# A change to a kernel

A Trainium2 kernel in raw Bass. Each change is traced through the code before it is run; then its result is given, and at the end why.

## The inputs

From the reference program:

~~~python
D_MODEL = 1024
BATCH = 1
SEQ = 256
DEPTH = 2
N_MEM = 256
RMS_EPS = 1e-6
N_SUBNORMS = 6
ML_HEADS = 4
ML_QK_DIM = D_MODEL // 2 // ML_HEADS
ML_V_DIM = D_MODEL // ML_HEADS
ML_CHUNK = 64
ML_GATE_CAP = 15.0
ML_IN_WIDTH = 2 * ML_HEADS * ML_QK_DIM + 2 * D_MODEL + 2 * ML_HEADS
SB_HEADS = 16
SB_HEAD_DIM = D_MODEL // SB_HEADS
SB_BLOCK = 128
XA_HEADS = 4
XA_HEAD_DIM = D_MODEL // XA_HEADS
D_FF = -(-8 * D_MODEL // (3 * 256)) * 256
N_ML_LAYERS = (DEPTH + 1) // 2
N_SB_LAYERS = DEPTH // 2
DEPTH_2 = 1
CHUNK = 64
Q_BLOCK = 128
EPS = 1e-6
HG_HEADS = 4
HG_DK = 128
HG_DV = 128
HG_WIDTH = HG_HEADS * HG_DK
FOX_HEADS = 8
FOX_DH = 64
FOX_WIDTH = FOX_HEADS * FOX_DH
MEM_HEADS = 4
MEM_DH = 128
MEM_WIDTH = MEM_HEADS * MEM_DH
N_BRANCH = 3
D_FF_2 = 2816
CONV_W = 3
IN_SPLITS = (HG_WIDTH, HG_WIDTH, HG_WIDTH, HG_WIDTH,
             FOX_WIDTH, FOX_WIDTH, FOX_WIDTH, FOX_HEADS,
             MEM_WIDTH, N_BRANCH * D_MODEL)
_drawn_inputs = setup_inputs
def setup_inputs(seed=0):
    out = dict(first_inputs(seed))
    for name, value in second_inputs(seed + 1).items():
        if name != "x":
            out[name + "_2"] = value
    return out
def setup_inputs(seed=0):
    import zlib
    import numpy as np
    out = dict(_drawn_inputs(seed))
    spreads = {}
    factors = {'ml_head_gain': 2.983,
     'mem_2': 2.677,
     'norm_mix_g_2': 8.0,
     'norm_mem_g_2': 8.0,
     'hgrn_lb_logits_2': 8.0,
     'hgrn_norm_g_2': 8.0,
     'fox_f_bias_2': 8.0,
     'fox_q_norm_g_2': 8.0,
     'fox_k_norm_g_2': 8.0,
     'mem_q_norm_g_2': 8.0,
     'mem_k_norm_g_2': 8.0,
     'norm_ffn_g_2': 8.0,
     'ffn_conv_b_2': 27.442}
    for name, (base, spread) in spreads.items():
        noise = np.random.default_rng([zlib.crc32(name.encode()), seed]).standard_normal(out[name].shape)
        drawn = base * np.exp(spread * noise) if base else spread * noise
        out[name] = __import__('jax').numpy.asarray(drawn.astype(out[name].dtype))
    for name, factor in factors.items():
        out[name] = (out[name] * factor).astype(out[name].dtype)
    return out
~~~

## The kernel

This version passes the check below. Parts that the changes do not touch are left out, as marked.

~~~python
from contextlib import ExitStack
import concourse.bass as bass
from concourse import mybir
ALU = mybir.AluOpType
ACT = mybir.ActivationFunctionType
AX = mybir.AxisListType
F32 = mybir.dt.float32
BF16 = mybir.dt.bfloat16
F32R = mybir.dt.float32r
U8 = mybir.dt.uint8
EPS = 1e-6
BIG = -1.0e30
D = 1024
NT = 2
FF = 2816
FT = FF // 128
NJ = FT // 2
# ... lines 18 to 26 stand in the diff
row_in2 row_in3 row_in4 row_in5 sb_a sb_c sb_hi sb_k sb_ln sb_lo sb_q sb_t sb_v sb_w sb_z sbv_act sbv_dve
tm_first w_first w_hi w_lo w_raw0 w_raw1 w_raw2 w_used x_in0 x_in1 xe xm xo xo_hi xp xq xs xt xv xw ya_hi
ya_lo yb_hi yb_lo z_T z_hi z_lo
"""
# ... lines 31 to 39 stand in the diff
        ("f_u", 1), ("f_min", 1), ("f_c", 1), ("f_ng", 1), ("fv_dve", 1), ("f_gq", 1), ("f_cc", 1), ("mq_dve", 1)),
        "heads_T": (("ya_T", 4), ("fqT_T", 4), ("fkT_T", 4), ("mkT_T", 4), ("mqT_T", 4)),
        "heads_a": (("fqT_a", 2), ("fkT_a", 2), ("mkT_a", 2), ("mqT_a", 2)),
        "heads_d": (("fqT_d", 2), ("fkT_d", 2), ("mkT_d", 2), ("mqT_d", 2)),
        "heads_n": (("fq_n", 2), ("fk_n", 2), ("mq_n", 2), ("mk_n", 2)),
}
class Piece:
    def __init__(self, n, of, raw, hi, lo):
        self.n, self.of, self.raw, self.hi, self.lo = n, of, raw, hi, lo
class Chunk:
    def __init__(self, n, src, view, pieces, tm_no, cut):
        self.n, self.src, self.view, self.pieces, self.tm_no, self.cut = n, src, view, pieces, tm_no, cut
        self.end = pieces[-1].n + 1
class Rows:
    def __init__(self, h, l, sem, need):
        self.h, self.l, self.sem, self.need, self.met = h, l, sem, need, 0
class Tiles:
    def __init__(self, tiles):
        self.tiles = tiles
    def __getitem__(self, i):
        return self.tiles[i[1]][:, i[2]]
def build_program(nc, I, out):
    ctx = ExitStack()
    with ctx:
        def sb(name, shape, dt=F32):
            return ctx.enter_context(nc.sbuf_tensor(name, shape, dt))
        ps = ctx.enter_context(nc.psum_tensor("ps", [128, 8, 512], F32))
        raw = sb("raw", [128, NRAW, 2048])
        whi = sb("whi", [128, NSP, 1024], F32R)
        wlo = sb("wlo", [128, NSP, 1024], F32R)
        xr = sb("xr", [128, NT, D])
        xn = sb("xn", [128, NT, D])
# ... lines 72 to 75 left out
        ident = sb("ident", [128, 128])
        identb = sb("identb", [128, 128], BF16)
        mInc = sb("mInc", [128, 128], BF16)
        mStr = sb("mStr", [128, 128], BF16)
        mRow = sb("mRow", [128, 128], BF16)
        selr = sb("selr", [128, 8], F32R)
        lvl = sb("lvl", [128, 8, 128], U8)
        onesf = sb("onesf", [128, 256])
        gcol = sb("gcol", [128, 240])
        mhalf = sb("mhalf", [128, 8])
# ... lines 86 to 91 stand in the diff
        def rr(off, k):
            return RR[:, off:off + 256 * k].rearrange("p (k t) -> p k t", t=256)
        taken = [0]
# ... lines 95 to 100 left out
        XTh, XTl, memTh, memTl = rr(0, 8), rr(2048, 8), rr(4096, 8), rr(6144, 8)
# ... lines 102 to 109 left out
        def two(x):
            return x.rearrange("p (a c) -> p a c", a=2)
# ... lines 112 to 115 left out
        def gain1(l, i):
            return gcol[:, l * 48 + i * 8:l * 48 + i * 8 + 8]
# ... lines 118 to 123 left out
        pieces = []
# ... lines 125 to 217 left out
        def end(name):
            return C[name].end
        S = {}
        for name in NAMES.split():
            S[name] = ctx.enter_context(nc.semaphore(name))
        before = {}
# ... lines 224 to 228 left out
        def at(name, n):
            return S[name], before.get(name, 0) + n
        n_st = [stats(1) for _ in range(8)]
        half_sq = [(stat(1), stat(1)) for _ in range(NT)]
# ... lines 233 to 238 left out
        junk, b15, acol, emc, fcc, gq8 = stat(8), stat(2), stat(16), stat(16), stat(16), stat(1)
        den_st = [(stat(4), stat(4), stat(4)) for _ in range(NT)]
        lb_mx, lb_e, lb_sum, lb, oml = stat(4), stat(8), stat(4), stat(4), stat(4)
        q3 = reg(0, 1024).rearrange("p (h t) -> p h t", h=4)
        k3 = reg(1024, 1024).rearrange("p (h t) -> p h t", h=4)
        V4 = reg(2048, 2064).rearrange("p (t h d) -> p t h d", t=2, h=4)
        DP = reg(4112, 1536).rearrange("p (h c) -> p h c", h=4)
        og = reg(5648, 2048).rearrange("p (t d) -> p t d", t=2)
        sq = reg(9488, 512)
        rows = reg(7696, 1792).rearrange("p (n t) -> p n t", t=256)
        ig, fg, spc, av, mv_, dv = (rows[0:4, i, :] for i in range(6))
# ... lines 250 to 253 left out
        f_prod = [reg(1024 + 512 * i, 512) for i in range(2)]
# ... lines 255 to 269 left out
        hi = reg(6656, 1024).rearrange("p (t d) -> p t d", t=2)
# ... lines 271 to 292 left out
        def half_bank(k, banks):
            return banks[k // 4 * 2 + k % 2], k % 4 // 2
        def up_banks(f, j):
            return (0, 2) if f == 2 and j == 0 else (4, 6)
        def tensor_program(pe):
            def fm(name, X, bank):
                for i in range(2):
                    fm_piece(name, X, bank, i)
# ... lines 301 to 316 stand in the diff
                pe.wait_ge(S["w_lo"], p.n + 1)
                for k in range(8):
                    if X.met <= k:
                        pe.wait_ge(X.sem, X.need[k])
                        X.met = k + 1
                    for part in ("hi", "lo") if k == 0 else ("lo", "hi"):
                        if part == "hi":
                            m = pe.matmul(two(ps[:, bank, :]), p.hi[:, k, :], XT2[:, k, :, :], start=k == 0, stop=k == 7)
# ... lines 325 to 327 left out
            def first_hi(n, t, after):
                r = slice(128 * t, 128 * t + 128)
                for k in range(8):
                    if after:
                        pe.wait_ge(S["n_lo"], 56 + 8 * t + k + 1)
                    for i in n:
                        p = first[i]
                        if not t and k == 0:
                            pe.wait_ge(S["w_hi"], p.n + 1)
# ... lines 337 to 369 left out
            def gate_rows(name, X, bank, m, n):
                p, = C[name].pieces
                pe.wait_ge(S["w_lo"], p.n + 1)
# ... lines 373 to 379 left out
            def turn(src, nk, sem, need, banks, done, own=False):
                for t in range(NT):
                    pe.wait_ge(*at(sem, need[t]))
                    for k in range(nk):
                        b, half = (banks[k], 0) if own else half_bank(k, banks)
                        m = pe.transpose(ps[:, b, 256 * half + 128 * t:256 * half + 128 * t + 128],
                                         src[:, t, 128 * k:128 * k + 128], ident[:, :])
# ... lines 387 to 393 stand in the diff
            def keys(l, j, bank, M):
                fm(f"K{l}_{j}", M, bank)
            def values(l, j, half, M, banks=(6, 7)):
                tm(f"V{l}_{j}{half}", M, 4 * (half == "b"), 8, banks)
            def out_chunk(name, i, X, second=None):
                tm(f"{name}{i}", X, 4 * (i // 2), 8, (i % 2, 2 + i % 2), second)
# ... lines 400 to 457 left out
            def feed_forward(f, X):
# ... lines 459 to 491 left out
                for j in range(NJ):
                    if f == 2 and j == 0:
                        continue
                    if j >= 1:
                        pe.wait_ge(S["f_gate"], NJ * f + j)
                    for i, p in enumerate(C[f"g{f}_{j}"].pieces):
                        wide(p, X, 4 + i)
                    if j >= 1:
                        pe.wait_ge(S["f_up"], NJ * f + j)
                    elif f == 0:
                        pe.wait_ge(S["K_dve"], 4)
# ... lines 503 to 505 left out
                    for i, p in enumerate(C[f"u{f}_{j}"].pieces):
                        wide(p, X, 6 + i)
                    if j >= 2:
                        down(j - 2)
                down(NJ - 2)
                down(NJ - 1)
# ... lines 512 to 521 stand in the diff
            fm("mlk1", X, 0)
            pe.wait_ge(*at("mlq1", 1))
            tm("mlv0a", X, 0, 8, (1, 2), ("ml_fg", 1))
            tm("mlv0b", X, 4, 8, (1, 2))
            pe.wait_ge(*at("ml_a", 1))
            pe.wait_ge(*at("ml_d", 1))
            for t in range(NT):
                pe.transpose(ps[:, 4, 8 * t:8 * t + 4], av[:, 128 * t:128 * t + 128], ident[0:4, 0:4])
# ... lines 530 to 534 left out
            pe.wait_ge(*at("ml_ng", 1))
            for h in (1, 2, 3, 0):
                b = 4 + h
                if h == 0:
                    pe.wait_ge(*at("mlk0", 1))
# ... lines 540 to 545 left out
                pe.matmul(ps[:, b, 256:384], sel, lg[:, 128:256], start=False, stop=True,
                          skip_group_check=True).then_inc(S["ml_log"], 1)
# ... lines 548 to 640 left out
            def sb_values(p):
# ... lines 642 to 648 left out
                for h in range(2):
                    o = ps[64 * h:64 * h + 64, 3 if p < 6 else 4, :]
                    d = 128 * p + 64 * h
                    pe.matmul(o[:, c:c + 256], Vs[:, 0, d:d + 64], Aw[p % 2][:, h, 0:256], start=True, stop=False,
                              skip_group_check=True)
# ... lines 654 to 753 left out
            def level(j, i):
                n = 128 if i == 7 else 64
                b0 = 4 + 2 * (j % 2)
                if i == 7:
                    pe.wait_ge(*at("h_k", 1))
                    pe.wait_ge(S["h_q"], 2)
                    pair = [(k8[:, g, :], q8[:, g, :]) for g in range(8)]
                else:
# ... lines 762 to 769 left out
                    pair = [(g, late(g, 1 << i)) for g in g8]
# ... lines 771 to 852 left out
            def fox_values(g):
                pe.wait_ge(S["fx_pa"], 2 * g + 2)
                pe.wait_ge(S["fx_pd"], 2 * g + 2)
                for h4 in range(4):
                    h, c = 4 * g + h4, 256 * (h4 // 2)
                    o = ps[64 * (h % 2):64 * (h % 2) + 64, 4, :]
                    pe.matmul(o[:, c:c + 256], fv[:, 0, 64 * h:64 * h + 64], PTf[:, h4, 0:256], start=True, stop=False,
                              skip_group_check=True)
# ... lines 861 to 944 left out
            Xm = Rows(XTh, XTl, S["mT_lo"], [k + 1 for k in range(8)])
            out_chunk("mo", 0, Xm)
            turn(mg[:, :, 512:1024], 4, "mg", (7, 8), (4, 5, 6, 7), "mT_T", own=True)
            pe.wait_ge(S["mt"], 7)
            out_chunk("mo", 1, Xm, ("mt", 8))
            tm_tile("mo2", Xm, 4, 8, 0, 0)
# ... lines 951 to 957 stand in the diff
                                 ident[:, :]).then_inc(S["n_T"], 1)
            tm_piece("mo3", Xm, 4, 8, 3, 1, 0).then_inc(S["w_used"], 1)
            tile_rows(0)
            tm_piece("mo3", Xm, 4, 8, 3, 1, 1).then_inc(S["w_used"], 1)
            pe.wait_ge(S["mo_add"], 2)
            first = C["g2_0"].pieces + C["u2_0"].pieces
# ... lines 964 to 973 left out
        def scalar_program(act):
            made = [0]
            own = [0]
            def hi_to(n):
                while made[0] < min(n, len(pieces)):
                    p = pieces[made[0]]
                    if p.n == 0:
                        act.wait_ge(S["w_first"], 16)
                    elif p.n == 1 or pieces[p.n - 1].of != p.of:
                        act.wait_ge(S[f"w_raw{p.of % NRAW}"], 16 * (p.of // NRAW + 1))
                    if p.n >= NSP:
                        act.wait_ge(S["w_used"], p.n - NSP + 1)
                    act.activation(p.hi, p.raw, ACT.Copy).then_inc(S["w_hi"], 1)
                    made[0] += 1
            def past(name):
                hi_to(end(name) + NSP)
            def step(i):
                own[0] += 1
                i.then_inc(S["act_step"], 1)
                return own[0]
            def squares(no):
                for t in range(NT):
                    if no == 0:
                        act.wait_ge(S[f"x_in{t}"], 16)
                    else:
                        act.wait_ge(S["resid"], 2 * no - 1 + t)
                    act.activation(xn[:, t, :], xr[:, t, :], ACT.Square, accum_out=n_st[no][t][0]).then_inc(S["n_sq"], 1)
            def mem_squares(i):
# ... lines 1002 to 1009 stand in the diff
                        act.wait_ge(S["n_lo"], 8 * no + k - 1)
                    act.activation(XTh[:, k, :], ps[:, b, 256 * half:256 * half + 256], ACT.Copy,
                                   scale=g[:, k:k + 1]).then_inc(S["n_hi"], 1)
            def mem_hi(i, part, g):
                for k in range(4):
                    b, half = half_bank(k, (6, 7))
# ... lines 1016 to 1018 left out
                    act.activation(memTh[:, 4 * part + k, :], ps[:, b, 256 * half:256 * half + 256], ACT.Copy,
                                   scale=g[:, 4 * part + k:4 * part + k + 1]).then_inc(S["m_hi"], 1)
            def post_squares(i, first, second):
                for t in range(NT):
                    sem, v = (first, second)[t]
                    act.wait_ge(*at(sem, v))
                    act.activation(heads(xn[:, t, :], 2), ps[:, 2 * t:2 * t + 2, :], ACT.Square,
                                   accum_out=pa_st[i][t][0]).then_inc(S["pa_sq"], 1)
# ... lines 1027 to 1036 stand in the diff
                for t in range(NT):
                    e = act.activation(P_of[l][h % 3][:, t, :], ps[:, 4 + h % 2, 256 * t:256 * t + 256], ACT.Exp,
                                       bias=ns[:, t:t + 1], scale=scale, accum_out=sm[:, t:t + 1])
                e.then_inc(S["xe"], 1)
            def weights(l, h):
                act.wait_ge(S["xw"], 4 * l + h + 1)
                act.activation(PT_of[l][h % 2], two(ps[:, 6, :]), ACT.Copy).then_inc(S["xt"], 1)
            def outputs(l, h, nk, dst):
                act.wait_ge(S["xv"], 4 * l + h + 1)
                act.activation(dst[:, h * nk:h * nk + nk, :].rearrange("p a t -> p (a t)"), ps[:, 7, 0:256 * nk],
                               ACT.Copy).then_inc(S["xo_hi"], 1)
# ... lines 1048 to 1062 left out
            def feed_forward(f):
                def hidden(j):
# ... lines 1065 to 1070 left out
                    for i in range(2):
                        k = 2 * j + i
                        c = act.activation(two(tmp)[:, i, :], two(f_sum[j % 2])[:, i, :], ACT.Identity,
                                           scale=taps(2, k), bias=taps(3, k))
                    c.then_inc(S["f_tap2"], 1)
                def conv_gelu(j):
                    tmp = f_tmp[j % 2]
                    act.wait_ge(S["f_conv"], j + 1)
                    act.activation(tmp, tmp, ACT.Gelu).then_inc(S["f_act"], 1)
                for j in range(NJ):
# ... lines 1081 to 1085 left out
                    act.wait_ge(S["f_prod"], NJ * f + j + 1)
                    if j >= 3:
                        act.wait_ge(S["w_used"], end(f"d{f}_{j - 3}"))
                    act.activation(Hr[j % 3][:, 0:2, :].rearrange("p a t -> p (a t)"), f_prod[j % 2],
                                   ACT.Copy).then_inc(S["f_hi"], 1)
                    if j >= 2:
                        past(f"d{f}_{j - 2}")
                past(f"d{f}_{NJ - 2}")
            act.dma_start(grows[0:96, 0, :], I["norm_gains"].rearrange("l i (k p) -> (l i k) p", p=128)).then_inc(S["g1_in"], 16)
            act.dma_start(gb[0:4, 0:1], I["ml_b_gate"][:, 0:4].rearrange("o p -> p o")).then_inc(S["gb_in"], 16)
# ... lines 1096 to 1122 stand in the diff
            act.activation(emc, acol, ACT.Exp).then_inc(S["ml_em"], 1)
            for n, h in enumerate((1, 2, 3, 0)):
                act.wait_ge(S["ml_log"], n + 1)
# ... lines 1126 to 1147 stand in the diff
                    if t or h:
                        act.wait_ge(S["h_sq"], 4 * t + h)
                    act.activation(sq[:, 0:256], heads(xn[:, t, :], 4)[:, h, :], ACT.Square,
                                   accum_out=h_st[t][0][:, h:h + 1]).then_inc(S["h_sq"], 1)
# ... lines 1152 to 1155 left out
            act.activation(Kx[:, 2:4, :], two(ps[:, 1, :]), ACT.Copy).then_inc(S["K_act"], 1)
# ... lines 1157 to 1159 left out
            for k in range(8):
# ... lines 1161 to 1164 left out
                act.activation(XTh[:, k, :], ps[:, b, 256 * half:256 * half + 256], ACT.Copy,
                               scale=g[:, k:k + 1]).then_inc(S["z_hi"], 1)
# ... lines 1167 to 1198 left out
            def sb_q(c):
                past(f"sbq{c}")
                act.wait_ge(S["w_used"], end(f"sbq{c}"))
                act.activation(qT[:, 2 * c:2 * c + 2, :], two(ps[:, (0, 2, 0, 2)[c], :]), ACT.Copy,
                               scale=0.125).then_inc(S["sb_q"], 1)
# ... lines 1204 to 1377 left out
            def gate(i, banks):
# ... lines 1379 to 1434 left out
            def tile_hi(t, g, tiles=range(8)):
                for k in tiles:
                    b, half = half_bank(k, (4, 5, 6, 7))
                    n, o = 56 + 8 * t + k, 256 * half + 128 * t
                    act.wait_ge(S["n_T"], n + (1 if half else 3))
                    if half:
                        act.wait_ge(S["n_lo"], n - 1)
                    act.activation(XTh[:, k, 128 * t:128 * t + 128], ps[:, b, o:o + 128], ACT.Copy,
                                   scale=g[:, k:k + 1]).then_inc(S["n_hi"], 1)
# ... lines 1444 to 1452 left out
            act.wait_ge(S["gains"], 3)
            feed_forward(2)
        def vector_program(dve):
            made = [0]
            own = [0]
# ... lines 1458 to 1468 stand in the diff
            def step(i):
                own[0] += 1
                i.then_inc(S["dve_step"], 1)
                return own[0]
            def gain_columns(i):
                n, o, b = ((96, 0, 6), (53, 96, 6), (88, 149, 4))[i]
                dve.wait_ge(S["gains_T"], i + 1)
                dve.tensor_copy(gcol[:, o:o + n], ps[:, b, 0:n]).then_inc(S["gains"], 1)
            def normed(no, tiles=range(NT)):
                for t in tiles:
                    dve.wait_ge(S["n_r"], 2 * no + t + 1)
                    dve.tensor_scalar(xn[:, t, :], xr[:, t, :], n_st[no][t][2], None, ALU.mult).then_inc(S["n_x"], 1)
# ... lines 1481 to 1484 left out
            def rest(h, l, bank, half, g, sem, need, done):
                dve.wait_ge(*at(sem, need))
                dve.scalar_tensor_tensor(l, ps[:, bank, 256 * half:256 * half + 256], g, h.bitcast(F32), ALU.mult,
                                         ALU.subtract).then_inc(S[done], 1)
# ... lines 1489 to 1497 left out
            def post_add(i):
                for t in range(NT):
                    dve.wait_ge(S["pa_sq"], 2 * i + t + 1)
                    dve.wait_ge(S[f"row_in{i}"], 16)
                    dve.tensor_tensor(heads(xn[:, t, :], 2), ps[:, 2 * t:2 * t + 2, :], heads(grow[:, i % 4, :], 2),
                                      ALU.mult).then_inc(S["pa_m"], 1)
                    dve.wait_ge(S["pa_m"], 2 * i + t + 1)
# ... lines 1505 to 1510 stand in the diff
            def first_tile(dst, name, bank, sem):
                dve.wait_ge(S["tm_first"], C[name].tm_no)
                dve.tensor_copy(dst, ps[:, bank, :]).then_inc(S[sem], 1)
            def soft(l, h, scale):
# ... lines 1515 to 1517 left out
                dve.wait_ge(S["dve_step"], step(dve.tensor_reduce(nm, two(ps[:, 4 + h % 2, :]), AX.X, ALU.max, negate=True)))
                dve.tensor_scalar(ns, nm, scale, None, ALU.mult).then_inc(S["xm"], 1)
                dve.wait_ge(S["xe"], 4 * l + h + 1)
                dve.wait_ge(S["dve_step"], step(dve.reciprocal(ri, sm)))
                dve.tensor_tensor(P, P, ri.unsqueeze(2).to_broadcast([128, 2, 256]), ALU.mult).then_inc(S["xp"], 1)
            def outputs(l, h, nk, dh, dl):
                dve.wait_ge(S["xo_hi"], 4 * l + h + 1)
                dve.tensor_tensor(dl[:, h * nk:h * nk + nk, :].rearrange("p a t -> p (a t)"), ps[:, 7, 0:256 * nk],
                                  dh[:, h * nk:h * nk + nk, :].rearrange("p a t -> p (a t)").bitcast(F32),
                                  ALU.subtract).then_inc(S["xo"], 1)
# ... lines 1528 to 1541 left out
            def feed_forward(f):
                for j in range(NJ):
# ... lines 1544 to 1548 left out
                    dve.tensor_reduce(two(f_sum[j % 2]), ps[:, bg:bg + 2, :].rearrange("p b (a t) -> p b t a", a=2), AX.X, ALU.add).then_inc(S["f_gate"], 1)
                    past(f"g{f}_{j}")
                    if f == 2:
                        a4, tmp = two(f_sum[j % 2]), two(f_tmp[j % 2])
                        dve.wait_ge(S["f_tap2"], j + 1)
                        for i in range(2):
                            k = 2 * j + i
                            dve.wait_ge(S["dve_step"], step(dve.scalar_tensor_tensor(
# ... lines 1557 to 1559 left out
                        c.then_inc(S["f_conv"], 1)
                    dve.wait_ge(S["w_used"], end(f"u{f}_{j}"))
                    dve.tensor_reduce(two(f_prod[j % 2]), ps[:, bu:bu + 2, :].rearrange("p b (a t) -> p b t a", a=2), AX.X, ALU.add).then_inc(S["f_up"], 1)
                    past(f"u{f}_{j}")
                    dve.wait_ge(S["f_act"], e)
                    dve.wait_ge(S["f_up"], e)
                    dve.tensor_tensor(f_prod[j % 2], f_prod[j % 2], f_tmp[j % 2], ALU.mult).then_inc(S["f_prod"], 1)
                    dve.wait_ge(S["f_hi"], e)
                    dve.tensor_tensor(Hr[j % 3][:, 2:4, :].rearrange("p a t -> p (a t)"), f_prod[j % 2],
                                      Hr[j % 3][:, 0:2, :].rearrange("p a t -> p (a t)").bitcast(F32),
                                      ALU.subtract).then_inc(S["f_lo"], 1)
                    if j >= 2:
# ... lines 1572 to 1579 stand in the diff
            pair(q3[:, 0:2, :], "mlq0", 4, "mlq0")
            past("mlq1")
# ... lines 1582 to 1587 stand in the diff
            dve.scalar_tensor_tensor(av, ig, 15.0, spc, ALU.mult, ALU.add).then_inc(S["ml_a"], 1)
            dve.wait_ge(*at("ml_a", 1))
            dve.wait_ge(S["dve_step"], step(dve.tensor_tensor_scan(mv_, av, av, 0.0, ALU.max, ALU.max)))
            dve.tensor_tensor(dv, spc, mv_, ALU.subtract).then_inc(S["ml_d"], 1)
            dve.wait_ge(*at("sel", 2))
# ... lines 1593 to 1607 stand in the diff
            past("mlv1b")
            for h in range(4):
                dve.wait_ge(S["ml_qk"], h + 1)
                dve.wait_ge(S["ml_dec"], 4)
# ... lines 1612 to 1618 stand in the diff
            dve.wait_ge(S["gains"], 2)
            dve.wait_ge(S["dve_step"], step(dve.tensor_tensor(lb_mx, l0, l1, ALU.max)))
            dve.tensor_tensor(lb_e[:, 0:4], l0, lb_mx, ALU.subtract)
            dve.tensor_tensor(lb_e[:, 4:8], l1, lb_mx, ALU.subtract).then_inc(S["lb_e"], 1)
            dve.wait_ge(*at("lb_exp", 1))
            dve.wait_ge(S["dve_step"], step(dve.tensor_tensor(lb_sum, lb_e[:, 0:4], lb_e[:, 4:8], ALU.add)))
            dve.wait_ge(S["dve_step"], step(dve.reciprocal(lb_sum, lb_sum)))
            dve.wait_ge(S["dve_step"], step(dve.tensor_tensor(lb, lb_e[:, 0:4], lb_sum, ALU.mult)))
            bounds = step(dve.tensor_scalar(oml, lb, -1.0, 1.0, ALU.mult, ALU.add))
            past("mlo0b")
            past("mlo1b")
            for t in range(NT):
# ... lines 1631 to 1642 stand in the diff
                dve.wait_ge(S["ml_og"], 4)
                for h in range(4):
                    z = dve.scalar_tensor_tensor(hs[:, h, :], hs[:, h, :], h_st[t][2][:, h:h + 1],
                                                 og[:, t, 256 * h:256 * h + 256], ALU.mult, ALU.mult)
# ... lines 1647 to 1693 left out
                dve.wait_ge(S["dve_step"], step(dve.scalar_tensor_tensor(s, ps[:, b:b + 2, 0:384], 0.0, s, ALU.max, ALU.add)))
# ... lines 1695 to 1794 left out
                dve.tensor_tensor(early(kq, L), early(kq, L), early(kflat, L), ALU.mult).then_inc(S["h_m1"], 1)
# ... lines 1796 to 1854 left out
            dve.tensor_tensor(kq7[:, :, 0, :], kq7[:, :, 0, :], k4[:, :, 0, :], ALU.mult).then_inc(S["h_m1"], 1)
# ... lines 1856 to 1868 left out
            dve.wait_ge(S["dve_step"], step(dve.scalar_tensor_tensor(fl, fl, 0.0, fc, ALU.min, ALU.subtract)))
# ... lines 1870 to 1872 left out
            dve.wait_ge(S["dve_step"], step(dve.tensor_scalar(lg[0:8, :], fc, -1.0, None, ALU.mult)))
# ... lines 1874 to 1883 left out
                dve.tensor_tensor(hg[:, t, :], hg[:, t, :], o, ALU.mult).then_inc(S["h_z"], 1)
# ... lines 1885 to 1911 left out
                    dve.wait_ge(S["dve_step"], step(dve.tensor_reduce(m, ps[:, 4:8, cols[t]], AX.X, ALU.max)))
                    dve.wait_ge(S["dve_step"], step(dve.tensor_tensor(m, m, fcol, ALU.add)))
                    dve.tensor_tensor(m, fcol, m, ALU.subtract).then_inc(S["fx_m"], 1)
# ... lines 1915 to 1925 left out
                    dve.tensor_copy(PTf[:, h4, :], ps[:, 4 + h4, 0:384]).then_inc(S["fx_pd"], 1)
# ... lines 1927 to 2014 left out
        def gpsimd_program(pool):
            own = [0]
            def step(i):
                own[0] += 1
                i.then_inc(S["pool_step"], 1)
                return own[0]
# ... lines 2021 to 2041 left out
            pool.memset(ident[:, :], 0.0)
            z = step(pool.memset(identb[:, :], 0.0))
            pool.memset(mhalf[:, :], -0.5).then_inc(S["mhalf"], 1)
            pool.wait_ge(S["pool_step"], z)
# ... lines 2046 to 2055 stand in the diff
            pool.tensor_tensor(selr[:, :], ident[:, 0:8], ident[:, 32:40], ALU.add).then_inc(S["sel"], 1)
            for m, cm, st_, base in ((mInc, -1, 1, 0), (mStr, -1, 1, -1), (mRow, 1, -1, 0)):
                pool.wait_ge(S["pool_step"], step(pool.memset(m[:, :], 0.0)))
# ... lines 2059 to 2126 left out
                pool.tensor_tensor(kq, kq, late(qflat, 1 << i), ALU.mult).then_inc(S["h_m2"], 1)
            head_norm(0)
            pool.wait_ge(S["h_e"], 16)
            pool.tensor_tensor(kq7[:, :, 1, :], kq7[:, :, 1, :], q4[:, :, 1, :], ALU.mult).then_inc(S["h_m2"], 1)
# ... lines 2131 to 2135 left out
            for n, half in enumerate((0, 0, 1, 1)):
                for t in range(NT):
                    dst = mg[:, t, 512 * half:512 * half + 512]
# ... lines 2139 to 2147 left out
                pool.tensor_tensor(r, m, mhalf[:, 0:1], ALU.pow).then_inc(S["n_r"], 1)
        def sync_program(sp):
            for t in range(NT):
                sp.dma_start(xr[:, t, :], x2[:, t, :]).then_inc(S[f"x_in{t}"], 16)
            for c in order:
                if c.n >= NRAW:
                    sp.wait_ge(S["w_lo"], order[c.n - NRAW].end)
                src, sem = c.src.rearrange("(k p) c -> p k c", p=128), S[f"w_raw{c.n % NRAW}"]
# ... lines 2156 to 2204 left out
~~~

## The check

Each version is built for the chip and then run in the instruction-level simulator with its race detector on. The run must end, and the outputs must be finite and agree with the reference within bounds. A version can fail by a data race, a semaphore race, a deadlock, NaN or inf, wrong values, a read of memory that it has not written, or a refusal by the build. The simulator fills memory that was never written with NaN and refuses most reads of bytes that still belong to an earlier tile.

## Change 1, to the kernel above

~~~diff
--- before.py
+++ after.py
@@ -18,9 +18,9 @@
 NRAW = 3
 NSP = 4
 NAMES = """
-K_act K_dve V_act V_dve act_step constants dve_step f_act f_cols f_conv f_first f_gate f_hi f_lo f_prod
-f_tap2 f_up fb_in fx_e fx_m fx_p fx_pa fx_pd fx_s fx_t fx_v g1_in g2_in g3_in gains gains_T gate gb_in h_A
-h_A01m h_cp h_d h_e h_f h_m1 h_m2 h_n h_o h_q h_r h_sq h_z half_sq heads_T heads_a heads_d heads_n hg_act
+K_act K_dve Rb_T Rb_in V_act V_dve act_step constants dve_step f_act f_cols f_conv f_first f_gate f_hi f_lo
+f_prod f_tap2 f_up fb_in fx_e fx_m fx_p fx_pa fx_pd fx_s fx_t fx_v g1_in g2_in g3_in gains gains_T gate gb_in
+h_A h_A01m h_cp h_d h_e h_f h_m1 h_m2 h_n h_o h_q h_r h_sq h_z half_sq heads_T heads_a heads_d heads_n hg_act
 hn_r hn_sq hn_ss ho_r ho_sq ho_ss lg_zero lo_first m2_act m2_dve mT_T mT_hi mT_lo m_T m_hi m_lo m_r m_sq m_x
 mem0_in0 mem0_in1 mem1_in0 mem1_in1 mg mg0 ml_act ml_cols ml_dec ml_dve ml_hs ml_log ml_num ml_og ml_p ml_qk
 ml_z mlv_act mlv_dve mo_add mt n_T n_hi n_lo n_r n_sq n_x out pa_m pa_r pa_sq pool_step resid row_in0 row_in1
@@ -31,9 +31,9 @@
 SHARED = {
         "constants": (("mhalf", 1), ("ident", 1), ("identb", 1), ("sel", 2), ("masks", 3), ("ones", 2), ("levels", 1), ("v_ones",
         1), ("am0", 1)),
-        "ml_act": (("mlq1", 1), ("ml_ig", 1), ("ml_fg", 1), ("ml_lf", 1), ("mlk1", 1), ("ml_em", 1), ("lb_exp", 1)),
-        "ml_dve": (("mlq0", 1), ("ml_b15", 1), ("ml_a", 1), ("ml_d", 1), ("ml_ng", 1), ("mlk0", 1), ("ml_acol", 1),
-        ("lb_e", 1)),
+        "ml_act": (("mlq1", 1), ("ml_ig", 1), ("ml_fg", 1), ("ml_lf", 1), ("ml_em", 1), ("lb_exp", 1)),
+        "ml_dve": (("mlq0", 1), ("ml_b15", 1), ("ml_g", 1), ("ml_a", 1), ("ml_d", 1), ("ml_ng", 1), ("mlk0", 1), ("mlk1", 1), ("ml_acol",
+        1), ("lb_e", 1)),
         "m2_act": (("mk_act", 1), ("mv_act", 1), ("h_ln", 1), ("hi_act", 1), ("fq_act", 1), ("fk_act", 1), ("h_A01",
         1), ("f_ln", 1), ("fv_act", 1), ("mq_act", 1)),
         "m2_dve": (("mk_dve", 1), ("mv_dve", 1), ("h_k", 1), ("h_G", 1), ("hi_dve", 1), ("fq_dve", 1), ("fk_dve", 1),
@@ -86,6 +86,7 @@
         st = sb("st", [128, 592])
         gb = sb("gb", [128, 4])
         fcr = sb("fcr", [8, 256])
+        Rb = sb("Rb", [128, 256])
         ar = sb("ar", [128, 13056])
         def reg(off, n):
             return ar[:, off:off + n]
@@ -301,16 +302,26 @@
             def fm_piece(name, X, bank, i):
                 p = C[name].pieces[i]
                 o = ps[:, bank, 256 * i:256 * i + 256]
-                if p.n == 1:
-                    pe.wait_ge(S["lo_first"], 1)
-                else:
-                    pe.wait_ge(S["w_lo"], p.n + 1)
+                pe.wait_ge(S["w_lo"], p.n + 1)
                 for k in range(8):
                     if X.met <= k:
                         pe.wait_ge(X.sem, X.need[k])
                         X.met = k + 1
                     pe.matmul(o, p.hi[:, k, :], X.h[:, k, :], start=k == 0, stop=False)
                     pe.matmul(o, p.hi[:, k, :], X.l[:, k, :], start=False, stop=False)
+                    m = pe.matmul(o, p.lo[:, k, :], X.h[:, k, :], start=False, stop=k == 7)
+                m.then_inc(S["w_used"], 1)
+            def first_piece(X, o):
+                p = pieces[0]
+                pe.wait_ge(S["w_hi"], 1)
+                for k in range(8):
+                    pe.wait_ge(S["n_hi"], k + 1)
+                    pe.matmul(o, p.hi[:, k, :], X.h[:, k, :], start=k == 0, stop=False)
+                    pe.wait_ge(X.sem, X.need[k])
+                    X.met = k + 1
+                    pe.matmul(o, p.hi[:, k, :], X.l[:, k, :], start=False, stop=False)
+                pe.wait_ge(S["lo_first"], 1)
+                for k in range(8):
                     m = pe.matmul(o, p.lo[:, k, :], X.h[:, k, :], start=False, stop=k == 7)
                 m.then_inc(S["w_used"], 1)
             def wide(p, X, bank):
@@ -387,7 +398,7 @@
                         if t:
                             m.then_inc(S[done], 1)
             def norm_rows(no):
-                turn(xn, 8, "n_x", (2 * no + 1, 2 * no + 2), (0, 1, 2, 3), "n_T")
+                turn(xn, 8, "n_x", (2 * no - 1, 2 * no), (0, 1, 2, 3), "n_T")
                 return Rows(XTh, XTl, S["n_lo"], [8 * no + k + 1 for k in range(8)])
             def mem_rows(i, part):
                 turn(mem_n[i][:, :, 512 * part:512 * part + 512], 4, "m_x", (2 * i + 1, 2 * i + 2), (6, 7), "m_T")
@@ -512,10 +523,23 @@
             pe.wait_ge(S["g1_in"], 16)
             pe.wait_ge(*at("ident", 1))
             pe.transpose(ps[:, 6, 0:96], grows[0:96, 0, :], ident[0:96, 0:96]).then_inc(S["gains_T"], 1)
-            X = norm_rows(0)
-            pe.wait_ge(S["n_lo"], 2)
-            fm("mlq0", X, 4)
+            for t in range(NT):
+                pe.wait_ge(S[f"x_in{t}"], 16)
+                for k in range(8):
+                    b, half = half_bank(k, (0, 1, 2, 3))
+                    m = pe.transpose(ps[:, b, 256 * half + 128 * t:256 * half + 128 * t + 128], xr[:, t, 128 * k:128 * k + 128],
+                                     ident[:, :])
+                    if t:
+                        m.then_inc(S["n_T"], 1)
+            X = Rows(XTh, XTl, S["n_lo"], [k + 1 for k in range(8)])
+            first_piece(X, ps[:, 4, 0:256])
+            fm_piece("mlq0", X, 4, 1)
             fm("mlq1", X, 1)
+            for t in range(NT):
+                pe.wait_ge(S["n_r"], t + 1)
+                m = pe.matmul(ps[:, 5, 128 * t:128 * t + 128], n_st[0][t][2].to_broadcast([128, 128]), ident[:, :], start=True,
+                              stop=True, skip_group_check=True)
+            m.then_inc(S["Rb_T"], 1)
             gate_rows("mlg", X, 2, 4, 2)
             fm("mlk0", X, 3)
             pe.wait_ge(*at("mlq0", 1))
@@ -951,7 +975,7 @@
             tm_tile("mo3", Xm, 4, 8, 1, 0)
             tm_tile("mo2", Xm, 4, 8, 2, 1)
             def tile_rows(t):
-                pe.wait_ge(S["n_x"], 15 + t)
+                pe.wait_ge(S["n_x"], 13 + t)
                 for k in range(8):
                     b, half = half_bank(k, (4, 5, 6, 7))
                     pe.transpose(ps[:, b, 256 * half + 128 * t:256 * half + 128 * t + 128], xn[:, t, 128 * k:128 * k + 128],
@@ -1002,8 +1026,8 @@
                 for t in range(NT):
                     act.wait_ge(S[f"mem{i}_in{t}"], 16)
                     act.activation(mem_n[i][:, t, :], mem_tm[:, t, :], ACT.Square, accum_out=m_st[i][t][0]).then_inc(S["m_sq"], 1)
-            def norm_hi(no, g):
-                for k in range(8):
+            def norm_hi(no, g, tiles=range(8)):
+                for k in tiles:
                     b, half = half_bank(k, (0, 1, 2, 3))
                     act.wait_ge(S["n_T"], 8 * no + k + (1 if half else 3))
                     if half:
@@ -1027,10 +1051,10 @@
             def evac(dst, name, bank, sem, t=1):
                 act.wait_ge(*((S["w_used"], end(name)) if t else (S["tm_first"], C[name].tm_no)))
                 act.activation(dst, ps[:, bank, :], ACT.Copy).then_inc(S[sem], 1)
-            def through(dst, f, name, banks, sem):
+            def through(dst, f, name, banks, sem, scales=(1.0, 1.0)):
                 for t in range(NT):
                     act.wait_ge(*((S["w_used"], end(name)) if t else (S["tm_first"], C[name].tm_no)))
-                    act.activation(dst(t), ps[:, banks[t], :], f).then_inc(S[sem], 1)
+                    act.activation(dst(t), ps[:, banks[t], :], f, scale=scales[t]).then_inc(S[sem], 1)
             def exps(l, h, scale):
                 act.wait_ge(S["xm"], 4 * l + h + 1)
                 nm, ns, sm, ri = xa_st[l][h]
@@ -1096,27 +1120,28 @@
             act.dma_start(gb[0:4, 1:2], I["ml_b_gate"][:, 4:8].rearrange("o p -> p o")).then_inc(S["gb_in"], 16)
             act.wait_ge(*at("mhalf", 1))
             step(act.activation(junk, mhalf[:, :], ACT.Square))
+            act.wait_ge(S["gains"], 1)
+            norm_hi(0, gain1(0, 0), range(2))
+            hi_to(1)
+            norm_hi(0, gain1(0, 0), range(2, 8))
+            hi_to(2)
             squares(0)
-            hi_to(2)
-            act.wait_ge(S["gains"], 1)
-            norm_hi(0, gain1(0, 0))
             hi_to(4)
+            factors = [n_st[0][t][2] for t in range(NT)]
             past("mlq0")
             past("mlq1")
+            act.wait_ge(S["n_r"], 2)
             act.wait_ge(S["w_used"], end("mlq1"))
             act.activation(q3[:, 2:4, :], two(ps[:, 1, :]), ACT.Copy).then_inc(S["mlq1"], 1)
             past("mlg")
-            act.wait_ge(S["w_used"], end("mlg"))
-            act.wait_ge(*at("ml_b15", 1))
-            act.activation(ig, ps[0:4, 2, 0:256], ACT.Tanh, bias=b15[0:4, 0:1], scale=1.0 / 15.0).then_inc(S["ml_ig"], 1)
-            act.activation(fg, ps[0:4, 2, 256:512], ACT.Tanh, bias=b15[0:4, 1:2], scale=1.0 / 15.0).then_inc(S["ml_fg"], 1)
+            act.wait_ge(*at("ml_g", 1))
+            act.activation(ig, ig, ACT.Tanh, bias=b15[0:4, 0:1], scale=1.0 / 15.0).then_inc(S["ml_ig"], 1)
+            act.activation(fg, fg, ACT.Tanh, bias=b15[0:4, 1:2], scale=1.0 / 15.0).then_inc(S["ml_fg"], 1)
             act.wait_ge(*at("ml_fg", 1))
             act.wait_ge(S["act_step"], step(act.activation(fg, fg, ACT.Exp, scale=-15.0)))
             act.activation(fg, fg, ACT.Ln, bias=1.0).then_inc(S["ml_lf"], 1)
             past("mlk0")
             past("mlk1")
-            act.wait_ge(S["w_used"], end("mlk1"))
-            act.activation(k3[:, 2:4, :], two(ps[:, 0, :]), ACT.Copy).then_inc(S["mlk1"], 1)
             mem_squares(0)
             past("mlv0b")
             act.wait_ge(*at("ml_acol", 1))
@@ -1126,22 +1151,22 @@
                 act.activation(DP[:, h, 0:256], ps[:, 4 + h, 0:256], ACT.Exp, bias=acol[:, h:h + 1])
                 act.activation(DP[:, h, 256:384], ps[:, 4 + h, 256:384], ACT.Exp, bias=acol[:, 8 + h:9 + h]).then_inc(S["ml_dec"], 1)
             act.wait_ge(S["tm_first"], C["mlv0b"].tm_no)
-            act.activation(V4[:, 0, 0:2, 0:256], two(ps[:, 1, :]), ACT.Copy).then_inc(S["mlv_act"], 1)
+            act.activation(V4[:, 0, 0:2, 0:256], two(ps[:, 1, :]), ACT.Copy, scale=n_st[0][0][2]).then_inc(S["mlv_act"], 1)
             past("mlv1a")
             act.wait_ge(S["gains"], 2)
             mem_hi(0, 0, gain2(0))
             past("mlv1b")
             act.wait_ge(S["tm_first"], C["mlv1b"].tm_no)
-            act.activation(V4[:, 0, 2:4, 0:256], two(ps[:, 3, :]), ACT.Copy).then_inc(S["mlv_act"], 1)
+            act.activation(V4[:, 0, 2:4, 0:256], two(ps[:, 3, :]), ACT.Copy, scale=n_st[0][0][2]).then_inc(S["mlv_act"], 1)
             past("mlo0a")
             mem_hi(0, 1, gain2(0))
             act.wait_ge(*at("lb_e", 1))
             act.activation(lb_e, lb_e, ACT.Exp).then_inc(S["lb_exp"], 1)
             past("mlo0b")
             act.wait_ge(S["m_x"], 2)
-            through(lambda t: og[:, t, 0:512], ACT.Sigmoid, "mlo0b", (1, 2), "ml_og")
+            through(lambda t: og[:, t, 0:512], ACT.Sigmoid, "mlo0b", (1, 2), "ml_og", factors)
             past("mlo1b")
-            through(lambda t: og[:, t, 512:1024], ACT.Sigmoid, "mlo1b", (3, 0), "ml_og")
+            through(lambda t: og[:, t, 512:1024], ACT.Sigmoid, "mlo1b", (3, 0), "ml_og", factors)
             for t in range(NT):
                 act.wait_ge(S["ml_hs"], t + 1)
                 for h in range(4):
@@ -1458,11 +1483,11 @@
             def lo_to(n):
                 while made[0] < min(n, len(pieces)):
                     p = pieces[made[0]]
-                    if p.n == 2:
+                    if p.n == 1:
                         dve.wait_ge(S["lo_first"], 1)
-                    if p.n != 1:
+                    if p.n != 0:
                         dve.wait_ge(S["w_hi"], p.n + 1)
-                        dve.tensor_tensor(p.lo, p.raw, p.hi.bitcast(F32), ALU.subtract).then_inc(S["w_lo"], 2 if p.n == 2 else 1)
+                        dve.tensor_tensor(p.lo, p.raw, p.hi.bitcast(F32), ALU.subtract).then_inc(S["w_lo"], 2 if p.n == 1 else 1)
                     made[0] += 1
             def past(name):
                 lo_to(end(name) + NSP)
@@ -1505,6 +1530,10 @@
                     dve.wait_ge(S["pa_r"], 2 * i + t + 1)
                     dve.scalar_tensor_tensor(xr[:, t, :], xn[:, t, :], pa_st[i][t][2], xr[:, t, :], ALU.mult,
                                              ALU.add).then_inc(S["resid"], 1)
+            def scaled_pair(dst, name, bank, sem):
+                dve.wait_ge(S["w_used"], end(name))
+                dve.tensor_tensor(dst, two(ps[:, bank, :]), Rb[:, :].unsqueeze(1).to_broadcast([128, 2, 256]),
+                                  ALU.mult).then_inc(S[sem], 1)
             def pair(dst, name, bank, sem):
                 dve.wait_ge(S["w_used"], end(name))
                 dve.tensor_copy(dst, two(ps[:, bank, :])).then_inc(S[sem], 1)
@@ -1572,8 +1601,6 @@
                         past(f"d{f}_{j - 2}")
                 past(f"d{f}_{NJ - 2}")
             gain_columns(0)
-            normed(0)
-            lo_to(2)
             norm_lo(0, gain1(0, 0))
             lo_to(4)
             past("mlq0")
@@ -1582,6 +1609,12 @@
             past("mlg")
             dve.wait_ge(S["gb_in"], 32)
             dve.tensor_scalar(b15[0:4, :], gb[0:4, 0:2], 1.0 / 15.0, None, ALU.mult).then_inc(S["ml_b15"], 1)
+            dve.wait_ge(S["Rb_T"], 1)
+            dve.tensor_copy(Rb[:, :], ps[:, 5, 0:256]).then_inc(S["Rb_in"], 1)
+            dve.wait_ge(S["Rb_in"], 1)
+            dve.wait_ge(S["w_used"], end("mlg"))
+            dve.tensor_tensor(rows[0:4, 0:2, :], two(ps[0:4, 2, :]), Rb[0:4, :].unsqueeze(1).to_broadcast([4, 2, 256]),
+                              ALU.mult).then_inc(S["ml_g"], 1)
             dve.wait_ge(*at("ones", 1))
             dve.wait_ge(*at("ml_lf", 1))
             dve.wait_ge(S["dve_step"], step(dve.tensor_tensor_scan(spc, onesf[0:4, :], fg, 0.0, ALU.mult, ALU.add)))
@@ -1593,15 +1626,17 @@
             dve.wait_ge(S["dve_step"], step(dve.tensor_scalar(lg[0:4, :], mv_, -1.0, None, ALU.mult)))
             dve.scalar_tensor_tensor(lg[32:36, :], mv_, -1.0, lg[0:4, :].bitcast(F32), ALU.mult, ALU.subtract).then_inc(S["ml_ng"], 1)
             past("mlk0")
-            pair(k3[:, 0:2, :], "mlk0", 3, "mlk0")
+            scaled_pair(k3[:, 0:2, :], "mlk0", 3, "mlk0")
             past("mlk1")
+            scaled_pair(k3[:, 2:4, :], "mlk1", 0, "mlk1")
             mem_normed(0)
             past("mlv0a")
             past("mlv0b")
             dve.wait_ge(S["ml_cols"], 1)
             dve.tensor_copy(acol, ps[:, 4, 0:16]).then_inc(S["ml_acol"], 1)
             dve.wait_ge(S["w_used"], end("mlv0b"))
-            dve.tensor_copy(V4[:, 1, 0:2, 0:256], two(ps[:, 2, :])).then_inc(S["mlv_dve"], 1)
+            dve.tensor_scalar(V4[:, 1, 0:2, 0:256], two(ps[:, 2, :]), n_st[0][1][2], None,
+                              ALU.mult).then_inc(S["mlv_dve"], 1)
             past("mlv1a")
             gain_columns(1)
             mem_lo(0, 0, gain2(0))
@@ -1612,7 +1647,8 @@
                 dve.scalar_tensor_tensor(DP[:, h, :], ps[:, 4 + h, 0:384], 128.0 ** -0.5, DP[:, h, :], ALU.mult,
                                          ALU.mult).then_inc(S["ml_p"], 1)
             dve.wait_ge(S["w_used"], end("mlv1b"))
-            dve.tensor_copy(V4[:, 1, 2:4, 0:256], two(ps[:, 0, :])).then_inc(S["mlv_dve"], 1)
+            dve.tensor_scalar(V4[:, 1, 2:4, 0:256], two(ps[:, 0, :]), n_st[0][1][2], None,
+                              ALU.mult).then_inc(S["mlv_dve"], 1)
             past("mlo0a")
             mem_lo(0, 1, gain2(0))
             l0, l1 = gcol[:, 136:140], gcol[:, 140:144]
@@ -1631,12 +1667,15 @@
                 dn, rd, dm = den_st[t]
                 hs = heads(xn[:, t, :], 4)
                 dve.wait_ge(S["ml_num"], 4 * t + 4)
-                dve.wait_ge(S["dve_step"], step(dve.tensor_copy(dn, ps[:, 4:8, 256:257].rearrange("p h o -> p (h o)"))))
+                r = n_st[0][t][2]
+                dve.wait_ge(S["dve_step"], step(dve.tensor_scalar(dn, ps[:, 4:8, 256:257].rearrange("p h o -> p (h o)"), r, None,
+                                                                  ALU.mult)))
                 dve.wait_ge(*at("ml_em", 1))
                 dve.wait_ge(S["dve_step"], step(dve.scalar_tensor_tensor(dm, dn, -1.0, emc[:, 8 * t + 4:8 * t + 8],
                                                                          ALU.mult, ALU.max)))
                 dve.wait_ge(S["dve_step"], step(dve.tensor_tensor(dn, dn, dm, ALU.max)))
                 dve.wait_ge(S["dve_step"], step(dve.reciprocal(rd, dn)))
+                dve.wait_ge(S["dve_step"], step(dve.tensor_scalar(rd, rd, r, None, ALU.mult)))
                 dve.tensor_tensor(hs, ps[:, 4:8, 0:256], rd.unsqueeze(2).to_broadcast([128, 4, 256]),
                                   ALU.mult).then_inc(S["ml_hs"], 1)
                 dve.wait_ge(S["h_r"], t + 1)
@@ -2046,10 +2085,10 @@
             pool.affine_select(ident[:, :], ident[:, :], [[-1, 128]], ALU.not_equal, 1.0, base=0,
                                channel_multiplier=1).then_inc(S["ident"], 1)
             pool.wait_ge(*at("mhalf", 1))
+            p = pieces[0]
+            pool.wait_ge(S["w_hi"], 1)
+            pool.tensor_tensor(p.lo, p.raw, p.hi.bitcast(F32), ALU.subtract).then_inc(S["lo_first"], 1)
             norm(0)
-            second = pieces[1]
-            pool.wait_ge(S["w_hi"], 2)
-            pool.tensor_tensor(second.lo, second.raw, second.hi.bitcast(F32), ALU.subtract).then_inc(S["lo_first"], 1)
             pool.affine_select(identb[:, :], identb[:, :], [[-1, 128]], ALU.not_equal, 1.0, base=0,
                                channel_multiplier=1).then_inc(S["identb"], 1)
             pool.memset(lg.bitcast(F32), 0.0).then_inc(S["sel"], 1)
~~~

### Trace

1. Hunks in order.
   - `NAMES`: adds `Rb_T`, `Rb_in`. `SHARED`: `mlk1` moves from `ml_act` to `ml_dve`, and `ml_g` is added.
   - Buffer `Rb` [128,256] F32 (1 KiB per partition).
   - PE: `fm_piece` loses its special case and `first_piece` is added. `norm_rows` and `tile_rows` thresholds drop by 2.
   - PE opening: transposes `xr` instead of `xn` (banks 0-3), then runs an `Rb` matmul into bank 5.
   - ACT: `norm_hi` takes a tile range, `through` takes scales, the opening is reordered, the gates read SBUF, the `mlk1` copy is removed, and V and og are scaled by row factors.
   - DVE: `lo_to` skips piece 0 instead of 1. `scaled_pair`, the `Rb` copy and `ml_g` are added, `normed(0)` is removed, V is scaled, and `dn` and `rd` are multiplied by r.
   - Pool: low part of piece 0, before `norm(0)`.

2. Shared counts. Do DVE increments follow the new `ml_dve` list? Program order is mlq0, `ml_b15`, `ml_g`, `ml_a`, `ml_d`, `ml_ng`, mlk0, mlk1, `ml_acol`, `lb_e`, which equals the list. ACT gives mlq1, ig, fg, lf, em, lb_exp, also equal. Users through `at(name, n)` follow automatically.

3. `n_x`. `normed(0)` gave 2 increments. Norm `no` now ends at 2·no: for no=1 the waits are 1 and 2, and for no=7 `13 + t` gives 13 and 14. Both agree. Any other `n_x` wait lies in left-out lines.

4. Opening transposes. PE waits `x_in{t}` at 16 and writes banks 0-3, all t=0 first, then t=1 with `n_T`. ACT k=0 (bank 0, half 0) waits `n_T` 3, after k=2 has filled bank 0's other half. k=2 (half 1) waits `n_T` 3 and `n_lo` 1, so DVE has left bank 0. k=3 waits `n_lo` 2 for bank 1. k=7 waits `n_T` 8 and `n_lo` 6. The split into `range(2)` and `range(2, 8)` keeps every wait. No two engines meet in a bank.

5. Piece 0. Could `lo` or `hi` be read before writing? ACT makes hi after k=0,1: `w_hi` 1. Pool waits `w_hi` 1, writes `p.lo`, and increments `lo_first`. `first_piece` waits `w_hi` 1, then `n_hi` k+1 before X.h, then `X.need[k]` before X.l, and `lo_first` 1 before its eight lo products. It starts the group once (k=0) and stops at lo k=7. `X.met` ends at 8.

6. Counts on `w_lo`. DVE skips n=0; for n=1 it waits `lo_first` 1 and `w_hi` 2, then adds 2. So `w_lo` is 2, and `fm_piece("mlq0", X, 4, 1)` waiting for 2 is right; n=2 gives 3. Slot 0 of `wlo` is rewritten by piece 4 after `w_hi` 5, which ACT gives only after `w_used` 1. The raw reload waits `w_lo` at the chunk's end, behind `lo_first`, so Pool's read is covered.

7. Can the start deadlock? `gains` 1 needs `gains_T`, which needs Pool's `ident`, before Pool's first new wait. ACT's first two tiles need `n_T` and gains; DVE `norm_lo` needs `n_hi` only. ACT then makes pieces 0 and 1 and runs `squares(0)`; Pool's `norm(0)` follows, giving `n_r`. PE waits `n_r` only after mlq1, whose pieces 2 and 3 come from `hi_to(4)` and `lo_to(4)`. ACT's `n_r` 2 wait comes after pieces up to 7, needing `w_used` up to 4, all from mlq0 and mlq1. DVE `past("mlg")` needs piece 8, needing `w_used` 5 from the gate rows; those need `w_lo` 5, from DVE's earlier `past("mlq0")`. The chain ends.

8. The `Rb` matmul. lhsT is `n_st[0][t][2].to_broadcast([128, 128])`, rhs is `ident`: out[m,n] = Σ r[k]·ident[k,n] = r[n], token factor along the free axis. Both operands are fp32 in SBUF, output in PSUM, 128 columns. The second matmul has `start=True` in the same bank: does it damage the first? The Trainium skill's PSUM page says `first_mm` clears bits, not data, and the first group is finished. Columns 0-255 of bank 5 are written before `Rb_T`, on the last matmul; matmuls complete in order. The next writer of bank 5, the h=1 decay group, waits `ml_ng`, later on DVE than `Rb_in`. Closed.

9. Gates. DVE waits `Rb_in` 1 and `w_used` end of mlg, then multiplies `two(ps[0:4, 2, :])` [4,2,256] by `Rb` broadcast into `rows[0:4, 0:2, :]`, which are exactly `ig` and `fg`. One PSUM input only, legal. ACT waits `ml_g`, which follows `ml_b15` on the same semaphore, so the bias is covered although its explicit wait went. tanh((r·g + b)/15) is kept. `tm("mlv0a", ..., ("ml_fg", 1))` names `ml_fg`, after `ml_g`, so bank 2 is freed before its use; the body of `tm` is left out.

10. K and the moved `mlk1`. DVE waits `w_used` for mlk1, multiplies bank 0 by `Rb`, and increments under the same name. ACT drops its copy, so k3[:, 2:4] still has one writer. Is there a cycle through `ml_acol`, behind it? mlk1 on PE precedes `ml_cols`, and its weights need only earlier work. Closed.

11. Algebra. K and V carry r of their own token. Q is left raw, so numerator and denominator both lack r of the query. `dn` is multiplied by r before the comparison with `emc`; `rd` = r/max(|dn|, e) then multiplies the raw numerator. The added in-place `tensor_scalar` on `rd` sits between `step` waits, respecting the skill's warning that DVE's own drain does not order a read after a write. V tile 0 uses factor 0 (banks 1, 3), tile 1 factor 1 (banks 2, 0); og uses `factors[t]` with (1,2) and (3,0). The ones column is not scaled, as required. Linear gain stays in XT. Values agree.

12. Ordering of the factor reads. ACT waits `n_r` 2 directly, before every scaled activation. DVE reads factors after `Rb_T`, and PE waited `n_r` 2 before that increment. `xn` is written by `squares(0)` and next by DVE `hs`; `n_sq`, `n_r`, `Rb_T` order them. Activation with a [P,1] scale is the form `norm_hi` already carries.

13. Weighing. No place fails. The SBUF total cannot be formed because buffers are left out; growth is 1 KiB. The riskiest new access is DVE's read of bank 5 into `Rb`, closed by `m.then_inc(S["Rb_T"], 1)` after both matmuls and `dve.wait_ge(S["Rb_T"], 1)`. Remaining doubt is a hidden `n_x` user or a builder check. The forecast is a pass.

Verdict before the run: it passes the check (chance of passing: 85 in 100).

### Result

The version passed the check. It also gave the right result on a Trainium2 chip.

## Why change 1 passed

A near version deadlocked:

~~~text
DeadlockException: Deadlock detected!
simulate(): machine quiescent with 58 timeline(s) still parked — deadlock:
  core 0 I-113: parked on SemWait { wait: SyncWait { sync_type: semaphore, id: 229, ant_name: Some("w_lo"), wait_mode: sem_ge_imm, wait_value: Some(53), wait_reg: None }, receive_overhead_ns: 0 }
  core 0 I-2707: parked on SemWait { wait: SyncWait { sync_type: semaphore, id: 196, ant_name: Some("n_hi"), wait_mode: sem_ge_imm, wait_value: Some(9), wait_reg: None }, receive_overhead_ns: 7 }
[cut]
~~~

From that version to this one:

~~~diff
--- before.py
+++ after.py
@@ -399,5 +399,5 @@
                             m.then_inc(S[done], 1)
             def norm_rows(no):
-                turn(xn, 8, "n_x", (2 * no + 1, 2 * no + 2), (0, 1, 2, 3), "n_T")
+                turn(xn, 8, "n_x", (2 * no - 1, 2 * no), (0, 1, 2, 3), "n_T")
                 return Rows(XTh, XTl, S["n_lo"], [8 * no + k + 1 for k in range(8)])
             def mem_rows(i, part):
@@ -976,5 +976,5 @@
             tm_tile("mo2", Xm, 4, 8, 2, 1)
             def tile_rows(t):
-                pe.wait_ge(S["n_x"], 15 + t)
+                pe.wait_ge(S["n_x"], 13 + t)
                 for k in range(8):
                     b, half = half_bank(k, (4, 5, 6, 7))
~~~

The place that could most easily break is a count. The change removes `normed(0)` from DVE, which gave `n_x` two increments, so every later threshold must drop by 2. The kernel writes `(2 * no - 1, 2 * no)` in `norm_rows` and `13 + t` in `tile_rows`: waits 1 and 2 for no=1, and 13 and 14 for no=7, where seven norms of two tiles have given 14.

The near version kept `2 * no + 1, 2 * no + 2`. At no=1 PE waits for 3, but `normed(1)` brings `n_x` only to 2. No transposes follow, so `n_T` stays at 8 while ACT's k=0 of no=1 needs 8 + 3 = 11, and `n_hi` stays at 8. I-2707 parked on `n_hi` 9, likely DVE in `norm_lo(1)`, whose body is left out; 8·1 + 0 + 1 = 9 fits. I-113 on `w_lo` 53 is likely SP's raw reload behind the stopped pipeline. PE's own entry is cut from the message.

The kept `15 + t` would also have waited beyond 14 (not run alone). The deciding rule comes from the code: a `wait_ge` is met only if its increments are issued. The new `Rb` path holds by `m.then_inc(S["Rb_T"], 1)`, and piece 0's low part by `lo_first`.

The trace in hindsight. The forecast was right. Step 3 decided the place shown by the near version: two increments fewer, waits 1 and 2 at no=1, 13 and 14 at no=7. Step 13 instead named the `Rb` read as riskiest; step 8 closes that too. The pass settles the doubts over a hidden `n_x` user, the space total and a builder check. Step 9 leaned on the unseen body of `tm`, step 12 on Pool's unseen `norm`, and step 7 on the left-out order of pieces and on `norm_lo`.

To carry over. When a change removes a block that increments a running semaphore, subtract its increments from every later absolute threshold on that name, including ones written as plain numbers such as `15 + t`, and compare the last wait with the total issued.
